# A change to a kernel

A Trainium2 kernel in raw Bass. Each change is traced through the code before it is run; then its result is given, and at the end why.

## The inputs

From the reference program:

~~~python
D_MODEL = 1024
BATCH = 1
SEQ = 512
DEPTH = 2
N_MIXERS = 2
N_ATTN_LAYERS = (DEPTH + 1) // 2
N_RWKV_LAYERS = DEPTH // 2
HEAD_DIM = 64
N_HEADS = D_MODEL // HEAD_DIM
N_META = 16
BLOCK = 128
D_FF = ((-(-8 * D_MODEL // 3)) + 255) // 256 * 256
DECAY_LORA = max(32, int(round(1.8 * D_MODEL ** 0.5 / 32)) * 32)
AAA_LORA = max(32, int(round(1.8 * D_MODEL ** 0.5 / 32)) * 32)
MV_LORA = max(32, int(round(1.3 * D_MODEL ** 0.5 / 32)) * 32)
GATE_LORA = max(32, int(round(0.6 * D_MODEL ** 0.8 / 32)) * 32)
RMS_EPS = 1e-6
GN_EPS = 64e-5
L2_EPS = 1e-12
kernel_name = 'hybrid_stickbreak_rwkv7_block'
_drawn_inputs = setup_inputs
def setup_inputs(seed: int = 0) -> dict:
    key = jax.random.key(seed)
    ks = jax.random.split(key, 32)
    D, H, N, F = D_MODEL, N_HEADS, HEAD_DIM, D_FF
    NA, NR = N_ATTN_LAYERS, N_RWKV_LAYERS
    def nrm(k, shape, scale):
        return jax.random.normal(k, shape, jnp.float32) * scale
    return {
        'x': nrm(ks[0], (BATCH, SEQ, D), 1.0),
        'meta_tokens': nrm(ks[1], (N_META, D), 1.0),
        'attn_norm': 1.0 + nrm(ks[2], (NA, D), 0.05),
        'w_qkv': nrm(ks[3], (NA, D, 3 * D), D ** -0.5),
        'w_o_attn': nrm(ks[4], (NA, D, D), D ** -0.5),
        'rwkv_norm': 1.0 + nrm(ks[5], (NR, D), 0.05),
        'rwkv_mu': jax.random.uniform(ks[6], (NR, 6, D), jnp.float32),
        'w_rkv': nrm(ks[7], (NR, 3, D, D), D ** -0.5),
        'w_o_rwkv': nrm(ks[8], (NR, D, D), D ** -0.5),
        'w0': jax.random.uniform(ks[9], (NR, D), jnp.float32, minval=-6.5, maxval=-1.5),
        'w1': nrm(ks[10], (NR, D, DECAY_LORA), D ** -0.5),
        'w2': nrm(ks[11], (NR, DECAY_LORA, D), DECAY_LORA ** -0.5),
        'a0': nrm(ks[12], (NR, D), 0.1),
        'a1': nrm(ks[13], (NR, D, AAA_LORA), D ** -0.5),
        'a2': nrm(ks[14], (NR, AAA_LORA, D), AAA_LORA ** -0.5),
        'v0': 1.0 + nrm(ks[15], (NR, D), 0.1),
        'v1': nrm(ks[16], (NR, D, MV_LORA), D ** -0.5),
        'v2': nrm(ks[17], (NR, MV_LORA, D), MV_LORA ** -0.5),
        'g1': nrm(ks[18], (NR, D, GATE_LORA), D ** -0.5),
        'g2': nrm(ks[19], (NR, GATE_LORA, D), GATE_LORA ** -0.5),
        'k_k': 0.85 + nrm(ks[20], (NR, D), 0.05),
        'k_a': 1.0 + nrm(ks[21], (NR, D), 0.05),
        'r_k': nrm(ks[22], (NR, H, N), 0.1),
        'ln_x_w': 1.0 + nrm(ks[23], (NR, D), 0.05),
        'ln_x_b': nrm(ks[24], (NR, D), 0.01),
        'ffn_norm': 1.0 + nrm(ks[25], (DEPTH, D), 0.05),
        'w_ffn_in': nrm(ks[26], (DEPTH, D, 2 * F), D ** -0.5),
        'w_ffn_out': nrm(ks[27], (DEPTH, F, D), F ** -0.5),
        'final_norm': 1.0 + nrm(ks[28], (D,), 0.05),
    }
def setup_inputs(seed=0):
    import zlib
    import numpy as np
    out = dict(_drawn_inputs(seed))
    spreads = {}
    factors = {'w1': 2.951,
     'w2': 2.902,
     'a0': 3.776,
     'v0': 72.452,
     'k_k': 2.712,
     'ln_x_w': 2.853,
     'ln_x_b': 8.0,
     'v1': 2.739,
     'v2': 2.753}
    for name, (base, spread) in spreads.items():
        noise = np.random.default_rng([zlib.crc32(name.encode()), seed]).standard_normal(out[name].shape)
        drawn = base * np.exp(spread * noise) if base else spread * noise
        out[name] = jnp.asarray(drawn.astype(out[name].dtype))
    for name, factor in factors.items():
        out[name] = (out[name] * factor).astype(out[name].dtype)
    return out
~~~

## The kernel

This version passes the check below. Parts that the changes do not touch are left out, as marked.

~~~python
import math
import concourse.bass as bass
from concourse import mybir
from concourse.alu_op_type import AluOpType as ALU
from contextlib import ExitStack
F32 = mybir.dt.float32
F32R = mybir.dt.float32r
BF16 = mybir.dt.bfloat16
ACT = mybir.ActivationFunctionType
ds = bass.ds
P = 128
D = 1024
T = 528
# ... lines 14 to 26 left out
C = 64
CHUNKS = -(-T // C)
TP = CHUNKS * C
# ... lines 30 to 98 left out
def split_lo(k, j, kt):
    k.nc.vector.tensor_tensor(k.w_lo[j][:, 0:kt, :], k.raw[j][:, 0:kt, :],
                              k.w_hi[j][:, 0:kt, :].bitcast(F32), ALU.subtract).then_inc(k.lo_ready[j].h, 1)
# ... lines 102 to 135 left out
class Attention:
# ... lines 137 to 288 left out
    def vector(self, dve):
# ... lines 290 to 294 left out
        def low(m):
            dve.wait_ge(self.xh_r.h, m + 1)
            nc.vector.scalar_tensor_tensor(k.x_lo[:, m, :], k.res[:, m, :], gain(m), k.x_hi[:, m, :].bitcast(F32), ALU.mult,
                                           ALU.subtract).then_inc(self.xl_r.h, 1)
# ... lines 299 to 327 left out
        def rest_low(p, hp):
            n = 4 * p + 2 * hp + 1
            dve.wait_ge(self.rhi_r.h, n + 1)
            nc.vector.tensor_tensor(self.part(b.rest_lo[hp], 1), self.part(b.rest[hp], 1),
                                    self.part(b.rest_hi[hp], 1).bitcast(F32), ALU.subtract).then_inc(self.rlo_far.h, 1)
# ... lines 333 to 342 left out
        def sums_low(p, hp):
            dve.wait_ge(self.shi_r.h, 2 * p + hp + 1)
            nc.vector.tensor_tensor(b.sum_lo[hp][:], b.rest[hp][:, 512:SCORES], b.sum_hi[hp][:].bitcast(F32),
                                    ALU.subtract).then_inc(self.slo_r.h, 1)
# ... lines 347 to 367 left out
        for p in range(PAIRS):
# ... lines 369 to 400 left out
            nc.vector.tensor_tensor(b.o_lo[:, p, 0:META], k.psg[:, 1, 0:META], b.o_hi[:, p, 0:META].bitcast(F32), ALU.subtract)
            nc.vector.tensor_tensor(b.o_lo[:, p, META:T], k.psg[:, 0, :], b.o_hi[:, p, META:T].bitcast(F32),
                                    ALU.subtract).then_inc(self.olo_r.h, 1)
            if not last:
                evict(3 * p + 4, 1)
    def gpsimd(self, pool):
# ... lines 407 to 439 left out
        for p in range(PAIRS):
            for hp in range(2):
                n = 4 * p + 2 * hp
                pool.wait_ge(self.rhi_r.h, n + 1)
                nc.gpsimd.tensor_tensor(self.part(b.rest_lo[hp], 0), self.part(b.rest[hp], 0),
                                        self.part(b.rest_hi[hp], 0).bitcast(F32), ALU.subtract).then_inc(self.rlo_near.h, 1)
# ... lines 446 to 457 left out
    def tensor(self, pe, out):
# ... lines 459 to 470 left out
        def products(i, t, c):
            j, out = i % 2, self.banks(i)[c]
            hi, lo = k.x_hi[:, t, c * HALF:c * HALF + HALF], k.x_lo[:, t, c * HALF:c * HALF + HALF]
            for n, (w, x) in enumerate(((k.w_hi[j], hi), (k.w_hi[j], lo), (k.w_lo[j], hi))):
                done = mm(out, w[:, t, :], x, start=t == 0 and n == 0, stop=t == KT - 1 and n == 2)
            if t == KT - 1:
                done.then_inc(self.half_d.h if c == 0 else k.unit_done[j].h, 1)
        def half(i, c, tiles=range(KT)):
# ... lines 479 to 483 left out
            for t in tiles:
                products(i, t, c)
# ... lines 486 to 563 left out
        for t in range(KT + lag):
            if t + ROWS_AHEAD < KT:
                turn(t + ROWS_AHEAD)
            if t < KT:
                pe.wait_ge(self.xl_r.h, t + 1)
                products(0, t, 0)
                products(0, t, 1)
# ... lines 571 to 573 left out
            if t >= lag:
                products(1, t - lag, 0)
                products(1, t - lag, 1)
# ... lines 577 to 659 left out
    s.one, s.five, s.six, s.two = Reused(att.turn_d, 8), Reused(att.z_d, 16), Reused(att.later_d, 16), Reused(att.half_d, 24)
# ... lines 661 to 675 left out
    before = ((FIRST_PAIRS + 1) // 2, FIRST_PAIRS // 2)[pair_set(q)]
# ... lines 677 to 679 left out
    def at(name, shape, offset, dt=F32):
# ... lines 681 to 717 left out
class Mlp:
# ... lines 719 to 763 left out
    def third_low(self, dve):
        k, u = self.k, self.u0 + 2
        dve.wait_ge(k.hi_ready[0].h, u // 2 + 1)
        k.nc.vector.tensor_tensor(self.b.third_lo[:], k.raw[0][:, 0:KT, :], self.b.third_hi[:].bitcast(F32), ALU.subtract)\
# ... lines 768 to 1032 left out
    def low_raw(self, dve, q):
        p = self.b.sets[pair_set(q)]
        self.wait_of(dve, self.s.high_a, q)
        self.k.nc.vector.tensor_tensor(p.lo[:], self.raw(q)[:, 0:3].rearrange("p a t c -> p (a t) c"), p.hi[:].bitcast(F32),
                                       ALU.subtract).then_inc(self.s.low_a.h, 1)
    def low_sums(self, dve, q, which):
# ... lines 1039 to 1041 left out
        self.k.nc.vector.tensor_tensor(p.s_lo[:, part], p.s[:, part], p.s_hi[:, part].bitcast(F32), ALU.subtract)\
# ... lines 1043 to 1049 left out
        same = raw[:, 3:4].to_broadcast([P, 2, KQ, P])
# ... lines 1051 to 1083 left out
    def middle_low(self, dve, c):
        dve.wait_ge(self.mh_r.h, c + 1)
        self.k.nc.vector.tensor_tensor(self.b.mid_lo[:, c % FHALF, self.t0:T], self.b.up[c % 2][:, self.t0:T],
                                       self.b.mid_hi[:, c % FHALF, self.t0:T].bitcast(F32), ALU.subtract).then_inc(self.ml_r.h, 1)
    def input_sum(self, dve, i):
# ... lines 1089 to 1093 left out
        if i in (1, 2):
            dve.wait_ge(s.t.h, s.t.at(4 * self.n + i))
            out, a, x = ((b.ts[:, 1], b.ts[:, 0], b.xq[:, 3]), (b.ts[:, 3], b.ts[:, 1], b.xq[:, 2]))[i - 1]
            self.k.nc.vector.scalar_tensor_tensor(out, a, -1.0, x, ALU.mult, ALU.subtract).then_inc(s.t.h, 1)
        else:
            out, a, x = (b.ts[:, 0], b.xq[:, 0], b.xq[:, 1]) if i == 0 else (b.ts[:, 2], b.xq[:, 3], b.xq[:, 1])
            self.k.nc.vector.tensor_tensor(out, a, x, ALU.subtract).then_inc(s.t.h, 1)
    def low_input(self, dve, i):
# ... lines 1102 to 1104 left out
        self.k.nc.vector.tensor_tensor(q[1], q[2], q[0].bitcast(F32), ALU.subtract).then_inc(s.bl.h, 1)
# ... lines 1106 to 1110 left out
    def vector(self, dve, b):
# ... lines 1112 to 1129 left out
        def low(m):
            dve.wait_ge(self.xh_r.h, m + 1)
            nc.vector.scalar_tensor_tensor(b.x_lo[:, m, self.t0:T], k.res[:, m, self.t0:T], self.gain(m),
                                           b.x_hi[:, m, self.t0:T].bitcast(F32), ALU.mult,
                                           ALU.subtract).then_inc(self.xl_r.h, 1)
# ... lines 1135 to 1485 left out
    def tensor(self, pe, b):
# ... lines 1487 to 1492 left out
        def products(i, rows, x_hi, x_lo, count):
            for c in range(len(self.spans)):
                for t in rows:
                    done = self.part(pe, i, t, x_hi, x_lo, count, c)
            return done
        self.first.finish(pe, self)
        for m in range(3, KT):
            u = begin(m)
            products(m, range(KT), b.o_hi, b.o_lo, KT).then_inc(k.unit_done[u % 2].h, 1)
# ... lines 1502 to 1506 left out
        for i in range(KT, KT + 2 * PLAIN):
# ... lines 1508 to 1519 left out
            else:
                products(i, range(KT), b.x_hi, b.x_lo, KT).then_inc(k.unit_done[u % 2].h, 1)
# ... lines 1522 to 1566 left out
        k, (at, size) = self.k, self.spans[c]
# ... lines 1568 to 1671 left out
        self.nc, self.at, self.end = nc, at, end
# ... lines 1673 to 1676 left out
        at = -(-self.at // 32) * 32
        assert at + size <= self.end, name
        self.at = at + size
# ... lines 1680 to 1687 left out
class Front:
# ... lines 1689 to 1725 left out
    def small_lo(self, dve, n):
        r, width = self.r, self.widths[n]
        dve.wait_ge(self.small_r.h, 2 * n + 1)
        self.k.nc.vector.tensor_tensor(by_width(r.small_lo[n][:], width), repeated(r.small_raw[n], width),
                                       by_width(r.small_hi[n][:].bitcast(F32), width), ALU.subtract).then_inc(self.small_r.h, 1)
# ... lines 1731 to 1781 left out
    def low_half(self, dve, m, c):
        hi, lo = self.dest(m)
        dve.wait_ge(self.hi_r.h, KT * c + m + 1)
        self.k.nc.vector.tensor_tensor(lo[:, self.cols(c)], self.r.tmp[m][:, self.cols(c)], hi[:, self.cols(c)].bitcast(F32),
                                       ALU.subtract).then_inc((self.odd_r if m % 2 else self.even_r).h, 1)
# ... lines 1787 to 1797 left out
    def weights_lo(self, dve, i):
        k, j = self.k, (self.u0 + i) % 2
        if i == V2:
            dve.wait_ge(k.hi_ready[j].h, (self.u0 + i) // 2 + 1)
            k.nc.vector.tensor_tensor(k.w_hi[j][C:P, 0:KT, :], k.raw[j][C:P, 0:KT, :],
                                      k.w_hi[j][C:P, 0:KT, :].bitcast(F32), ALU.subtract).then_inc(k.lo_ready[j].h, 1)
            return
        if i in self.narrow:
            width = self.narrow[i]
            dve.wait_ge(k.hi_ready[j].h, (self.u0 + i) // 2 + 1)
            k.nc.vector.tensor_tensor(by_width(k.w_lo[j][:, 0:KT, :], width), repeated(k.raw[j][:, 0:KT, :], width),
                                      by_width(k.w_hi[j][:, 0:KT, :].bitcast(F32), width), ALU.subtract)\
# ... lines 1810 to 1831 left out
    def low(self, eng, n):
        hi, lo = self.dest(n)
        eng.wait_ge(self.hi_r.h, KT + n + 1)
        eng.tensor_tensor(lo, self.r.tmp[n % AHEAD][:], hi.bitcast(F32), ALU.subtract)\
# ... lines 1836 to 2027 left out
    def vector(self, dve):
# ... lines 2029 to 2036 left out
        def v_evict(m):
            first, out = r.kk_in[:, m, PAD:TP], r.vv[:, m, PAD:TP]
            self.wait_freed(dve, V_UNITS[m] if m else V2)
            nc.vector.tensor_tensor(first, first, out, ALU.subtract).then_inc(self.v_step.h, 1)
# ... lines 2041 to 2045 left out
        def hidden_low(index, rank, ps, done):
            dve.wait_ge(self.hid_h.h, index + 1)
            for at in range(rank, P, 2 * rank):
                part = r.hid_s[at:at + rank, :].rearrange("p (a b) -> p a b", a=2)
                last = nc.vector.tensor_tensor(part, ps[at:at + rank], part.bitcast(F32), ALU.subtract)
# ... lines 2051 to 2059 left out
        def square_low(m):
            q = m % 2
            dve.wait_ge(self.sq_r.h, m + 1)
            nc.vector.tensor_tensor(r.sq_lo[q][:], r.sq[q][:], r.sq_hi[q][:].bitcast(F32), ALU.subtract)\
# ... lines 2064 to 2113 left out
        nc.vector.tensor_tensor(r.hid_s[C:P, :], r.hid[C:P, :], r.hid_s[C:P, :].bitcast(F32), ALU.subtract)\
# ... lines 2115 to 2164 left out
        nc.vector.tensor_tensor(r.n_split[low, :], r.n16[low, :], r.n_split[low, :].bitcast(F32),
                                ALU.subtract).then_inc(self.norm_r.h, 1)
# ... lines 2167 to 2170 left out
        nc.vector.tensor_tensor(r.ghid_lo, r.ghid[:, 0, :], r.ghid_hi[:, 0, :].bitcast(F32), ALU.subtract)
        for at in (G_REST, 3 * G_REST):
            part = slice(at, at + G_REST)
            nc.vector.tensor_tensor(r.ghid_hi[part, 1, :], r.ghid[part, 1, :], r.ghid_hi[part, 1, :].bitcast(F32), ALU.subtract)
# ... lines 2175 to 2196 left out
        at = VECTORS.index(('mu', 0))
# ... lines 2198 to 2425 left out
def chunk_stage(k, r, g2, wo):
    nc = k.nc
    with ExitStack() as tmp:
# ... lines 2429 to 2487 left out
        def steps(eng, step):
            for c in range(CHUNKS):
                step(c, c + 1, c % 2, c + 1 < CHUNKS)
        res_in, g_in, g_split, gate_d, gate_r = (
# ... lines 2492 to 2499 left out
        def sync(sp):
# ... lines 2501 to 2536 left out
            sp.dma_start(r.g_raw[:, 0, :, :], g2.src(0, 0)).then_inc(g_in.h, 16)
            for at in range(0, P, G_REST):
                sp.dma_start(r.g_raw[at:at + G_REST, 1, :, :], g2.src(0, 1)).then_inc(g_in.h, 16)
            keep_low(2)
            sp.wait_ge(inv_in.h, 64)
            for n in range(CHUNKS):
                if 1 < n < CHUNKS - 1:
# ... lines 2544 to 2549 left out
            sp.wait_ge(quad.h, 2 * CHUNKS)
# ... lines 2551 to 2555 left out
        def scalar(act):
# ... lines 2557 to 2576 left out
            def end_decay(n, p):
                nc.scalar.activation(w_end[p][:], r.gs[:, :, ds(n * C + C - 1, 1)], ACT.Exp,
                                     scale=DECAY).then_inc(wend_r.h, 1)
            def gate_out(c):
                act.wait_ge(gate_d.h, c + 1)
                nc.scalar.activation(chunk(r.gs, c), gate_ps.rearrange("p (m c) -> p m c", c=C), ACT.Copy)\
                    .then_inc(gate_r.h, 1)
            def av_out(n, p):
                act.wait_ge(av_d.h, n + 1)
                nc.scalar.activation(av[p][:], a_ps, ACT.Copy).then_inc(av_r.h, 1)
            def step(c, n, q, prep):
                p = 1 - q
                if c + 3 < CHUNKS and c:
                    lower(c + 3)
                if prep:
                    keys_turned(n, p)
                if 0 < c < CHUNKS - 4:
                    decays(c + 4)
                if c + 4 == CHUNKS:
                    act.wait_ge(scaled_p.h, CHUNKS)
                    nc.scalar.activation(bk[(CHUNKS - 1) % 3][:, :, 0, :], chunk(r.kk_in, CHUNKS - 1), ACT.Copy).then_inc(bk_r.h, 1)
                if prep:
                    values_turned(n, p)
                if not prep:
                    act.wait_ge(dx_d.h, level_count(c, 1))
                    unit_hi(k, act, u0, KT)
                act.wait_ge(u_d.h, c + 1)
                nc.scalar.activation(uv[q][C:P, :, :], u_ps[C:P].rearrange("p b (m c) -> p (b m) c", c=C),
                                     ACT.Copy).then_inc(u_r.h, 1)
                if prep:
                    if c > 0:
                        act.wait_ge(state_r.h, c)
                    end_decay(n, p)
                if not prep:
                    unit_hi(k, act, u0 + 1, KT)
                if c:
                    act.wait_ge(y_d.h, c)
                    nc.scalar.activation(chunk(r.xn, c), wy_ps, ACT.Copy).then_inc(y_r.h, 1)
                if c == 0:
                    lower(3)
                    decays(4)
                if prep:
                    act.wait_ge(t_d.h, level_count(n, 1))
                    nc.scalar.activation(quarter[:], t_ps, ACT.Copy).then_inc(quarter_r.h, 1)
                if prep:
                    gate_out(c)
                    av_out(n, p)
            decays(1)
            lower(0)
            keys_turned(0, 0)
            values_turned(0, 0)
            decays(2)
            lower(1)
            lower(2)
            decays(3)
            end_decay(0, 0)
            act.wait_ge(g_in.h, (1 + P // G_REST) * 16)
            nc.scalar.activation(r.g_hi[:], r.g_raw[:], ACT.Copy).then_inc(g_split.h, 1)
            av_out(0, 0)
            steps(act, step)
        def gpsimd(pool):
            def products(n):
                pool.wait_ge(exps.h, n + 1)
                if n >= 3:
                    pool.wait_ge(quad.h, 2 * (n - 2))
                nc.gpsimd.tensor_tensor(bk[n % 3][:, :, 1, :], chunk(r.aa, n), ch.w_inv[:], ALU.mult)
                nc.gpsimd.tensor_tensor(chunk(r.kk_in, n), chunk(r.kk_in, n), ch.w_inv[:], ALU.mult).then_inc(scaled_p.h, 1)
            pool.wait_ge(scaled_v.h, 1)
            front_evicted(pool)
            nc.gpsimd.memset(xt[0][:], 0.0).then_inc(zero_r.h, 1)
            products(1)
            for t in lane_x:
                nc.gpsimd.memset(t[:], 0.0).then_inc(zero_r.h, 1)
            pool.wait_ge(zero_r.h, 3)
            for t in lane_x:
                nc.gpsimd.memset(t[:, 0:W * (W + 1)].rearrange("l (i s) -> l i s", s=W + 1)[:, :, 0:1], 1.0)\
                    .then_inc(zero_r.h, 1)
            nc.gpsimd.memset(ch.state[:], 0.0).then_inc(zero_r.h, 1)
            nc.gpsimd.memset(turned, 0.0).then_inc(zero_r.h, 1)
            products(2)
# ... lines 2657 to 2663 stand in the diff
                dve.wait_ge(exps.h, n + 1)
                nc.vector.tensor_tensor(chunk(r.xn, n), chunk(r.xn, n), ch.w_ext[:, :, 0:C], ALU.mult)
                nc.vector.tensor_tensor(chunk(r.rr, n), chunk(r.rr, n), ch.w_ext[:, :, 1:C + 1], ALU.mult)\
                    .then_inc(scaled_v.h, 1)
            stepped = [0]
            def lane_done(op):
                op.then_inc(lane_step.h, 1)
                stepped[0] += 1
                dve.wait_ge(lane_step.h, stepped[0])
            def block_products(n, w):
                x, many = lane_x[n % 2], W // (2 * w)
                m = lane_m[:].rearrange("l a b c -> l (a b c)")[:, 0:many * w ** 3]
                t = lane_t[:].rearrange("l a b -> l (a b)")[:, 0:many * w * w]
                low21, x11 = blocks(lane_low[n % 2], w, w, 0), blocks(x, w, 0, 0)
                x22, out = blocks(x, w, w, w), blocks(x, w, w, 0)
                parts = m.rearrange("l (g i j c) -> l g i j c", g=many, i=w, j=w)
                sums = t.rearrange("l (g c j) -> l g c j", g=many, c=w)
                def rows_by(a):
                    return a.rearrange("l i (o c) -> l i o c", o=1).broadcast_to([LANES, w, w, w])
                def cols_by(a):
                    return a.rearrange("l c (o j) -> l o j c", o=1).broadcast_to([LANES, w, w, w])
                for g in range(many):
                    last = nc.vector.tensor_tensor(parts[:, g], rows_by(low21[:, g]), cols_by(x11[:, g]), ALU.mult)
                lane_done(last)
                lane_done(nc.vector.tensor_reduce(out=t, in_=m.rearrange("l (o c) -> l o c", c=w), op=ALU.add, axis=mybir.AxisListType.X))
                for g in range(many):
                    last = nc.vector.tensor_tensor(parts[:, g], rows_by(x22[:, g]), cols_by(sums[:, g]), ALU.mult)
                lane_done(last)
                return nc.vector.tensor_reduce(out=out, in_=parts, op=ALU.add, axis=mybir.AxisListType.X, negate=True)
            def small_blocks(n):
                if n == 0:
                    dve.wait_ge(zero_r.h, 7)
                elif n > 1:
                    dve.wait_ge(inv_out.h, 32 * (n - 1))
                dve.wait_ge(lane_in.h, 16 * (n + 1))
                l, x = lane_low[n % 2], lane_x[n % 2]
                t = lane_t[:].rearrange("l a b -> l (a b)")
                pair, x_pair = blocks(l, 1, 1, 0), blocks(x, 1, 1, 0)
                lane_done(nc.vector.tensor_scalar(x_pair[:, :, :, 0], pair[:, :, :, 0], -1.0, None, ALU.mult))
                low21, out = blocks(l, 2, 2, 0), blocks(x, 2, 2, 0)
                x10, x32 = blocks(x, 2, 0, 0)[:, :, 1, 0:1], blocks(x, 2, 2, 2)[:, :, 1, 0:1]
                part = t[:, 0:8].rearrange("l (g i) -> l g i", i=2)
                nc.vector.tensor_scalar(out[:, :, :, 1], low21[:, :, :, 1], -1.0, None, ALU.mult)
                lane_done(nc.vector.tensor_tensor(part, low21[:, :, :, 1], x10.broadcast_to([LANES, 4, 2]), ALU.mult))
                lane_done(nc.vector.scalar_tensor_tensor(out[:, :, :, 0], low21[:, :, :, 0], -1.0, part, ALU.mult, ALU.subtract))
                lane_done(nc.vector.tensor_tensor(part, out[:, :, 0, :], x32.broadcast_to([LANES, 4, 2]), ALU.mult))
                lane_done(nc.vector.tensor_tensor(out[:, :, 1, :], out[:, :, 1, :], part, ALU.add))
                lane_done(block_products(n, 4))
            def last_blocks(n):
                block_products(n, 8).then_inc(inv_r.h, 1)
                dve.wait_ge(inv_r.h, 2 * n + 1)
                nc.vector.tensor_copy(square(lane_xt[n % 2]), square(lane_x[n % 2]).rearrange("l i j -> l j i")).then_inc(inv_r.h, 1)
            def next_t(n):
                dve.wait_ge(t_d.h, level_count(n, 0))
                mask = ch.cross[:].rearrange("p (o g w) -> p o g w", o=1, w=W)
                nc.vector.tensor_tensor(block_cols_of_pairs(turned, W, 1), t_ps.rearrange("p m (g w) -> p m g w", w=W),
                                        mask.broadcast_to([P, KT, HC // W, W]), ALU.mult).then_inc(t_r.h, 1)
            def next_xt(n, p, e):
                dve.wait_ge(dx_d.h, level_count(n, e))
                if e == 1:
                    for rows in (slice(0, HC), slice(C, C + HC)):
                        part = xt[p][rows, :, HC:C]
                        last = nc.vector.tensor_tensor(part, part, dt_ps[rows, :, :], ALU.subtract)
                    last.then_inc(xt_r.h, 1)
                else:
                    part = block_cols_of_pairs(xt[p][:], W, 1)
                    nc.vector.tensor_tensor(part, part, dt_ps.rearrange("p m (g w) -> p m g w", w=W),
                                            ALU.subtract).then_inc(xt_r.h, 1)
            def next_xs(n, p):
                nc.vector.tensor_tensor(xs[p][:, :, 0:W], xs[p][:, :, 0:W], dx_ps[:, :, 0:W], ALU.subtract)\
                    .then_inc(xs_r.h, 1)
            quad_ps = pair_ps.rearrange("p b (m c) -> p b m c", c=2 * C)
            def masks(mask):
                rows, _ = mask.shape
                return mask.rearrange("p (o a c) -> p o a c", o=1, a=1).broadcast_to([rows, 2, KT // 2, C])
            def pairs(half):
                return slice(half * KT // 2, (half + 1) * KT // 2)
            def keys(n, half):
                dve.wait_ge(quad.h, 2 * n + half + 1)
                done = nc.vector.tensor_tensor(akm[0:C, :, :].rearrange("p (b m) c -> p b m c", b=2)[:, :, pairs(half), :],
                                               quad_ps[0:C, :, :, C:2 * C], masks(ch.strict[0:C, :]), ALU.mult)
                if n == 0:
                    done.then_inc(arm_r.h, 1)
            def reads(n, p, half):
                if n == 0:
                    return
                nc.vector.tensor_tensor(arm[p][:].rearrange("p (b m) c -> p b m c", b=2)[:, :, pairs(half), :],
                                        quad_ps[:, :, :, 0:C], masks(ch.incl[:]), ALU.mult).then_inc(arm_r.h, 1)
            def grow(q, c):
                dve.wait_ge(s_d.h, c + 1)
                nc.vector.tensor_tensor(ch.state[:], ch.state[:], s_ps, ALU.add).then_inc(s_step.h, 1)
                dve.wait_ge(s_step.h, c + 1)
                dve.wait_ge(wend_r.h, c + 1)
                nc.vector.tensor_tensor(ch.state[:], ch.state[:], w_end[q][:].broadcast_to([P, KT, C]),
                                        ALU.mult).then_inc(state_r.h, 1)
            def first_step(n, p, q):
                keys(n, 0)
                reads(n, p, 0)
                products(3)
                keys(n, 1)
                reads(n, p, 1)
                grow(q, 0)
# ... lines 2766 to 2777 stand in the diff
            def step(c, n, q, prep):
                p = 1 - q
                dve.wait_ge(av_r.h, c + 1)
                if c:
                    dve.wait_ge(w_d.h, c)
                    nc.vector.scalar_tensor_tensor(wt[:], wy_ps, -1.0, av[q][:], ALU.mult, ALU.subtract)\
                        .then_inc(wt_r.h, 1)
                else:
                    nc.vector.tensor_scalar(wt[:], av[q][:], -1.0, None, ALU.mult).then_inc(wt_r.h, 1)
                    first_step(n, p, q)
                    return
                if not prep:
                    for j in range(2):
                        unit_lo(k, dve, u0 + j, KT)
                if prep:
                    next_t(n)
                if c + 2 < CHUNKS:
                    last_blocks(c + 2)
                if prep:
                    next_xt(n, p, 0)
                    next_xs(n, p)
                    grow(q, c)
                    keys(n, 0)
                    reads(n, p, 0)
                if c + 4 < CHUNKS:
                    products(c + 4)
                if prep:
                    keys(n, 1)
                    reads(n, p, 1)
                    next_xt(n, p, 1)
                if c + 3 < CHUNKS:
                    small_blocks(c + 3)
            products(1)
            keys(0, 0)
            products(2)
            small_blocks(0)
            last_blocks(0)
            keys(0, 1)
            small_blocks(1)
            last_blocks(1)
            steps(dve, step)
        def tensor(pe):
            mm = nc.tensor.matmul
            def settle():
                pe.sem_inc(settled.h, 1)
            def keep(count):
                for i in range(count):
                    mm(k.psg[:, 0, HALF_BANK:2 * HALF_BANK], r.ghid_hi[:, 0, 0:P],
                       r.ghid_hi[:, 0, HALF_BANK:2 * HALF_BANK], start=True, stop=True)
            def l_products(n):
                wait_scaled(pe, n)
                if n > 3:
                    pe.wait_ge(quarter_r.h, n - 3)
                if n:
                    pe.wait_ge(low_r.h, n)
                settle()
                for h, m, rows in heads:
                    last = mm(l_ps[rows, m, :], r.xn[rows, m, n * C:n * C + C], bk[n % 3][rows, m, 1, :],
                              start=True, stop=True)
                last.then_inc(lps.h, 1)
            def wait_keys(n):
                wait_scaled(pe, n)
                if n:
                    pe.wait_ge(bk_r.h, n)
            def turn_bk(n):
                if n:
                    pe.wait_ge(arm_r.h, 2 * n)
                wait_keys(n)
                for m in range(KT):
                    last = nc.tensor.transpose(pair_ps[:, m // 4, (m % 4) * P:(m % 4) * P + P],
                                               bk[n % 3][:, m, :, :].rearrange("p a c -> p (a c)"), k.ident[:])
                last.then_inc(tb_d.h, 1)
            def turn_v(n):
                pe.wait_ge(bkt_r.h, n + 1)
                settle()
                for m in range(KT):
                    last = nc.tensor.transpose(pair_ps[0:C, m // 4, (m % 4) * P:(m % 4) * P + P],
                                               r.vv[:, m, n * C:n * C + C], k.ident[:])
                last.then_inc(tv_d.h, 1)
            def quads(n, half):
# ... lines 2858 to 2870 left out
                if n:
                    pe.wait_ge(xs_r.h, n)
                settle()
                for h, m, rows in heads:
                    last = mm(a_ps[rows, m, :], akm[0:C, at(h), :], uv[p][0:C, at(h), :], start=True, stop=True)
                last.then_inc(av_d.h, 1)
            def times_x(n, p, e):
                if e == 0:
                    pe.wait_ge(inv_in.h, 64 * (n + 2))
                    pe.wait_ge(low_r.h, min(n + 3, CHUNKS))
                else:
                    pe.wait_ge(xt_r.h, level_count(n, 0))
                    pe.wait_ge(t_r.h, n)
                settle()
                for h, m, rows in heads:
                    to = across(rows)
                    if e:
                        last = mm(t_ps[to.start:to.start + HC, m, :], low[n % 3][rows, m, 0:HC], xt[p][rows, m, HC:C],
                                  start=True, stop=True)
                    else:
                        last = mm(t_ps[to, m, :].rearrange("p (g w) -> p g w", w=W), low[n % 3][rows, m, :],
                                  block_cols(xt[p][rows, m, :], W, 1), start=True, stop=True)
                last.then_inc(t_d.h, 1)
            def x_times(n, p, e):
                if e:
                    pe.wait_ge(quarter_r.h, n)
                    pe.wait_ge(xs_r.h, n)
                else:
                    pe.wait_ge(t_r.h, n)
                settle()
                for m in range(KT):
                    for h, _, rows in heads[2 * m:2 * m + 2]:
                        at_x = across(rows)
                        if e:
                            low_rows, at_x = slice(rows.start, rows.start + HC), slice(at_x.start, at_x.start + HC)
                            last = mm(dt_ps[low_rows, m, :], xs[p][at_x, m, 0:HC], quarter[at_x, m, :], start=True, stop=True)
                        else:
                            last = mm(dt_ps[rows, m, :].rearrange("p (g w) -> p g w", w=W), xs[p][at_x, m, :],
                                      block_cols(turned[at_x, m, :], W, 1), start=True, stop=True)
                    if e == 0:
                        for h, _, rows in heads[2 * m:2 * m + 2]:
                            at_x = across(rows)
                            last = mm(dx_ps[at_x, m, 0:W], turned[at_x, m, :], xs[p][at_x, m, 0:W], start=True, stop=True)
                last.then_inc(dx_d.h, 1)
            def chain_w(c, q):
                pe.wait_ge(state_r.h, c)
                if c > 1:
                    pe.wait_ge(y_r.h, c - 1)
                settle()
                for h, m, rows in heads:
                    done = mm(wy_ps[rows, m, :], r.xn[rows, m, c * C:c * C + C], ch.state[rows, m, :], start=True, stop=True)
                done.then_inc(w_d.h, 1)
            def chain_u(c, q):
                pe.wait_ge(wt_r.h, c + 1)
                if c:
                    pe.wait_ge(xt_r.h, level_count(c, 1))
                    pe.wait_ge(s_step.h, c)
                    pe.wait_ge(gate_r.h, c)
                else:
                    pe.wait_ge(inv_in.h, 128)
                settle()
                for h, m, rows in heads:
                    last = mm(u_ps[C:P, h % 2, m * C:m * C + C], xt[q][rows, m, :], wt[rows, m, :], start=True,
                              stop=True)
                last.then_inc(u_d.h, 1)
            def y_state(c):
                for h, m, rows in heads:
                    mm(wy_ps[rows, m, :], ch.state[rows, m, :], r.rr[rows, m, c * C:c * C + C], start=m == 0, stop=True,
                       skip_group_check=True)
            def chain_y(c, q):
                pe.wait_ge(u_r.h, c + 1)
                for h, m, rows in heads:
                    last = mm(wy_ps[rows, m, :], uv[q][:, at(h), :], arm[q][:, at(h), :], start=False, stop=True,
                              skip_group_check=True)
                last.then_inc(y_d.h, 1)
            def chain_s(c, q):
                pe.wait_ge(u_r.h, c + 1)
                for h, m, rows in heads:
                    last = mm(s_ps[rows, m, :], bkt[q][:].rearrange("p m a c -> p m (a c)")[:, m, rows],
                              uv[q][:, at(h), :], start=True, stop=True)
# ... lines 2951 to 2957 stand in the diff
                   skip_group_check=True).then_inc(gate_d.h, 1)
            def step(c, n, q, prep):
                p = 1 - q
                if c == 0:
                    turn_bk(n)
                    keep(8)
                    turn_v(n)
                    keep(8)
                    quads(n, 0)
                    chain_u(c, q)
                    quads(n, 1)
                    chain_s(c, q)
                    l_products(3)
                    keep(8)
                    times_x(n, p, 0)
                    x_times(n, p, 0)
                else:
                    if c + 3 < CHUNKS:
                        l_products(c + 3)
                    if prep:
                        turn_bk(n)
                    chain_w(c, q)
                    if prep:
                        times_x(n, p, 0)
                        turn_v(n)
                    chain_u(c, q)
                    y_state(c)
                    if prep:
                        x_times(n, p, 0)
                        chain_s(c, q)
                        quads(n, 0)
                    chain_y(c, q)
                if prep:
                    times_x(n, p, 1)
                    if c:
                        quads(n, 1)
                    x_times(n, p, 1)
                    gate(c)
                    a_v(n, p)
            pe.wait_ge(k.pads.h, 16)
            front_evicted(pe)
            l_products(0)
            turn_bk(0)
            keep(8)
            turn_v(0)
            l_products(1)
            quads(0, 0)
            quads(0, 1)
            l_products(2)
            keep(44)
            a_v(0, 0)
            steps(pe, step)
        stage = State()
        stage.y_r, stage.quad, stage.zero_r, stage.res_in = y_r, quad, zero_r, res_in
        stage.load_res = load_res
        stage.sync = sync
        stage.scalar = scalar
        stage.gpsimd = gpsimd
        stage.vector = vector
        stage.tensor = tensor
        return stage
def rwkv_arrays(k):
    names = ('r', 'k', 'v', 'w', 'a', 'g')
    r = State()
    r.mus = {n: vcol(k, 'mu', i) for i, n in enumerate(names)}
    r.heads, r.omka, r.omu = k.heads, k.omka, k.omu
    r.ch = State()
    r.ch.mk = k.sem("chunk_masks")
    r.ch.incl, r.ch.strict, r.ch.cross = k.incl, k.strict, k.cross
    area = Area(k.nc, k.high_base, SBUF_END)
    r.base = area.at = -(-area.at // 32) * 32
    r.rows = area.tile("rows", [P, 6, KT, TP])
    r.gs, r.aa, r.rr, r.xn, r.vv, r.kk_in = (r.rows[:, n] for n in range(6))
    r.free = area.at
    first = Area(k.nc, r.free, SBUF_END)
    r.ch.exps = k.sem("c_exps")
    r.ch.scaled_v, r.ch.scaled_p = k.sem("c_scaled_v"), k.sem("c_scaled_p")
    r.ch.w_ext, r.ch.w_inv = first.tile("w_ext", [P, KT, C + 1]), first.tile("w_inv", [P, KT, C])
    r.ch.bk0 = first.tile("bk0", [P, KT, 2, C])
    r.first_end = first.at
# ... lines 3038 to 3067 left out
    r.g_raw = k.nc.alloc_sbuf_tensor_at("g2_raw", [P, 2, KT, P], F32, offset=k.res_base)
    r.g_lo = k.nc.alloc_sbuf_tensor_at("g2_lo", [P, KT, P], F32R, offset=k.res_base)
    r.g_hi = k.nc.alloc_sbuf_tensor_at("g2_hi", [P, 2, KT, P], F32R, offset=k.res_base + 8 * KT * P)
# ... lines 3071 to 3076 left out
class Output:
# ... lines 3078 to 3112 left out
    def vector(self, dve):
# ... lines 3114 to 3132 left out
        def low(m):
            dve.wait_ge(self.xh_r.h, m + 1)
            nc.vector.tensor_tensor(k.x_lo[:, m, META:T], self.fin[m % 2], k.x_hi[:, m, META:T].bitcast(F32), ALU.subtract)\
                .then_inc(self.xl_r.h, 1)
        dve.wait_ge(self.chunks.quad.h, 2 * CHUNKS)
# ... lines 3138 to 3161 left out
    def tensor(self, pe, out):
# ... lines 3163 to 3185 left out
        pe.wait_ge(self.chunks.y_r.h, CHUNKS - 1)
# ... lines 3187 to 3212 left out
~~~

## The check

Each version is built for the chip and then run in the instruction-level simulator with its race detector on. The run must end, and the outputs must be finite and agree with the reference within bounds. A version can fail by a data race, a semaphore race, a deadlock, NaN or inf, wrong values, a read of memory that it has not written, or a refusal by the build. The simulator fills memory that was never written with NaN and refuses most reads of bytes that still belong to an earlier tile.

## Change 1, to the kernel above

~~~diff
--- before.py
+++ after.py
@@ -2657,7 +2657,13 @@
             nc.gpsimd.tensor_scalar(r.center, k.heads[:], -1.0 / HD, None, ALU.mult).then_inc(zero_r.h, 1)
             pool.wait_ge(zero_r.h, 8)
             nc.gpsimd.tensor_tensor(r.center, r.center, k.ident[:], ALU.add).then_inc(zero_r.h, 1)
-            for n in range(3, CHUNKS):
+            products(3)
+            pool.wait_ge(g_split.h, 1)
+            nc.gpsimd.tensor_tensor(r.g_lo[:], r.g_raw[:, 0], r.g_hi[:, 0].bitcast(F32), ALU.subtract).then_inc(g_split.h, 1)
+            pool.wait_ge(g_split.h, 2)
+            nc.gpsimd.tensor_tensor(r.g_hi[C:P, 1], r.g_raw[C:P, 1], r.g_hi[C:P, 1].bitcast(F32),
+                                    ALU.subtract).then_inc(g_split.h, 1)
+            for n in range(4, CHUNKS):
                 products(n)
         def vector(dve):
             def products(n):
@@ -2766,12 +2772,8 @@
                 small_blocks(2)
                 last_blocks(2)
                 next_t(n)
-                dve.wait_ge(g_split.h, 1)
-                nc.vector.tensor_tensor(r.g_lo[:], r.g_raw[:, 0], r.g_hi[:, 0].bitcast(F32), ALU.subtract)
                 next_xt(n, p, 0)
                 next_xs(n, p)
-                nc.vector.tensor_tensor(r.g_hi[C:P, 1], r.g_raw[C:P, 1], r.g_hi[C:P, 1].bitcast(F32),
-                                        ALU.subtract).then_inc(g_split.h, 1)
                 products(4)
                 next_xt(n, p, 1)
                 small_blocks(3)
@@ -2951,7 +2953,7 @@
                 last.then_inc(s_d.h, 1)
             def gate(m):
                 if m == 0:
-                    pe.wait_ge(g_split.h, 2)
+                    pe.wait_ge(g_split.h, 3)
                 for a, (w, x) in enumerate(((r.g_hi[:, 0], r.ghid_hi[:, 0]), (r.g_hi[:, 0], r.ghid_lo), (r.g_lo, r.ghid_hi[:, 0]))):
                     mm(gate_ps, w[:, m, :], x[:, META:T], start=a == 0, stop=False, skip_group_check=True)
                 mm(gate_ps, r.g_hi[:, 1, m, :], r.ghid_hi[:, 1, META:T], start=False, stop=True,
~~~

### Trace

1. The diff, hunk by hunk.
- Hunk 1, `gpsimd`: `products(3)` is peeled out of the loop. Two subtractions follow, one writing `r.g_lo[:]` and one writing `r.g_hi[C:P, 1]`, behind `g_split` waits of 1 and 2, each adding 1. The loop now starts at 4.
- Hunk 2, `first_step` on VectorE: the same two subtractions and `dve.wait_ge(g_split.h, 1)` are removed.
- Hunk 3, `gate(0)` on TensorE: the `g_split` wait goes from 2 to 3.

2. Bytes per partition, with KT = 8, P = 128, C = 64, CHUNKS = 9.
- `g_raw` is [P, 2, 8, 128] fp32 at `res_base`, bytes 0 to 8191. `g_raw[:, 0]` is 0 to 4095 and `g_raw[:, 1]` is 4096 to 8191.
- `g_lo` is [P, 8, 128] F32R at `res_base`, bytes 0 to 4095, so it aliases `g_raw[:, 0]`.
- `g_hi` starts at 8·8·128 = 8192 and runs to 16383.
The first subtraction therefore works in place: element i of `g_lo` lies on element i of `g_raw[:, 0]`. The second reads `g_raw[64:128, 1]` and rewrites `g_hi[64:128, 1]` in place. No allocation changes.

3. Who writes the inputs first? The sync queue loads `g_raw[:, 0]` once and `g_raw[at:at + G_REST, 1]` for each `at`, each with `.then_inc(g_in.h, 16)`. ScalarE runs `act.wait_ge(g_in.h, (1 + P // G_REST) * 16)`, the full count, then copies all of `g_raw` to `g_hi` with `.then_inc(g_split.h, 1)`. GpSimd's `pool.wait_ge(g_split.h, 1)` follows that copy, which follows the loads. Both inputs are written before the read. ScalarE's read of `g_raw[:, 0]` is also complete before `g_lo` overwrites those bytes.

4. Values of `g_split`. ScalarE's copy gives 1. The `g_lo` subtraction, behind the wait for 1, gives 2. The `g_hi` subtraction, behind the wait for 2, gives 3. Can a wait be met by a different increment? Each increment waits on the one before, so each value has one source. `pe.wait_ge(g_split.h, 3)` covers both subtractions, and `gate(0)` reads `g_hi[:, 0]`, `g_lo` and `g_hi[:, 1]` after it. Later `gate(m)` calls stand behind that wait on the TensorE queue. The old total of 2 had one silent subtraction; now both increment, so 3 agrees.

5. Neighbours on GpSimd. The Trainium skill, "GPSIMD Engine Reference", warns that consecutive Pool instructions are no barrier between the Q7 cores. Before the new block, `products(3)` touches `bk[0]`, `aa`, `kk_in` and `w_inv`. After it, `products(4)` touches `bk[1]` and the same arrays. `aa` and `kk_in` come from `Area(k.nc, k.high_base, ...)` and `w_inv` from `Area(k.nc, r.free, ...)`, and not from `res_base`; the allocation of `bk` is not printed. The two subtractions touch disjoint bytes: 0–4095 with 8192–12287, against 4096–8191 with 12288–16383. They are separated by the wait for 2 in any case.

6. Can GpSimd's new wait close a cycle? GpSimd blocks on `g_split >= 1` after `products(3)` and before `products(4)`. ScalarE reaches the copy after `decays(1)`, `lower(0)`, `keys_turned(0, 0)`, `values_turned(0, 0)`, `decays(2)`, `lower(1)`, `lower(2)`, `decays(3)` and `end_decay(0, 0)`.
- The bodies of `decays` and `lower` are not printed.
- `products(4)` on GpSimd needs `exps >= 5`, which by the count `n + 1` comes from `decays(4)`. That call stands in step c = 0, after the copy in ScalarE's order.
- So nothing before the copy can depend on GpSimd's `products(4)` or later, or the old code would hang. The new wait for 1 is already implied by the wait that `products(4)` carries.
- `products(3)` waits `quad >= 2`, produced by `quads(0, 0)` and `quads(0, 1)`, and it stands before the new wait as it stood before `products(4)`.

7. TensorE's side. `gate(0)` comes at the end of step 0 and now needs GpSimd past `products(3)`. That call needs `exps >= 4` from `decays(3)`, in ScalarE's prologue, and `quad >= 2`, from TensorE's prologue. Both precede `gate(0)`. `l_products(3)` earlier in step 0 already has `wait_scaled(pe, 3)` and reads `bk[0][..., 1, :]`, which `products(3)` writes. The loads of `g_raw` stand on the sync queue before `sp.wait_ge(inv_in.h, 64)` and are unchanged. There is no cycle.

8. What goes with the removed block? VectorE loses `dve.wait_ge(g_split.h, 1)`, which placed the rest of its stream after ScalarE's prologue up to the copy. Step 0 on VectorE opens with `dve.wait_ge(av_r.h, c + 1)`. The first `av_r` increment comes from `av_out(0, 0)`, issued after the copy. The Trainium skill, "TensorE: Matmul & The Clock Gate", gives ScalarE's queue as strict FIFO. `grow(q, 0)` has its own `wend_r` wait. The instructions that followed the removed wait have their own waits or inherit them: `next_xt` waits on `dx_d`, `next_xs` stands behind that wait, and `products(4)` waits on `exps`. TensorE loses something too. `g_split >= 2` used to place `gate(0)` after VectorE's `next_xt(1, p, 0)` and `next_xs(1, p)`, which read `dt_ps` and `dx_ps`. Could `gate(0)` now write `gate_ps` while they read? Before `gate(0)`, `times_x(n, p, 1)` waits `xt_r >= level_count(1, 0)` and `t_r >= 1`, and `x_times(n, p, 1)` waits `xs_r >= 1`. Those waits keep the order.

9. Later writers of `res_base`. The residual reload (`load_res`, `res_in`) is in lines left out. It must follow the gate matmuls that read `g_lo` and `g_hi` there. All of those follow `g_split >= 3`, so the subtractions finish earlier by the same chain.

10. Legality on GpSimd. All operands are in SBUF, so the PSUM ban is not touched. Inputs are F32, with `g_hi` bitcast to F32, and the outputs are F32R tiles. Does GpSimd accept an F32R output? The Trainium skill does not say for compute instructions. The attention stage prints `nc.gpsimd.tensor_tensor(self.part(b.rest_lo[hp], 0), ..., b.rest_hi ... .bitcast(F32), ALU.subtract)`, the same hi/lo form, and its bitcast suggests an F32R pair. The allocation of `rest_lo` is left out, so this is support and not proof. The second subtraction spans partitions 64 to 127 on all three operands, which are cores 4 to 7, and its free shape is [8, 128]. Values are the same fp32 subtraction as before. Any lock on the port shared with VectorE costs time only.

11. Weighing. The semaphore chain has one source per value, no cycle appears, and the orders lost on VectorE and TensorE are held by other printed waits. The riskiest new access is GpSimd's in-place write of `g_lo` over `g_raw[:, 0]`. It is closed before by `pool.wait_ge(g_split.h, 1)` and after by `pe.wait_ge(g_split.h, 3)`. A small residue remains in the build's handling of an F32R output on GpSimd from partition 64. The version is expected to pass.

Verdict before the run: it passes the check (chance of passing: 88 in 100).

### Result

The version failed with a data race.

~~~text
RaceCondition: Serialization hazard (Pool instruction with Q7 core 0 reading SBUF partitions 64-79 then Pool instruction with Q7 core 4 reading SBUF partitions 64-79): the earlier instruction is Pool instruction #107 and engine Pool is only synchronized with Pool instructions through #106 when the current instruction issues; two Q7 cores both reading, or both writing, the same 16 SBUF partitions at the same time can corrupt data and hang the Pool engine (seen on trn2 hardware). Make the Pool engine wait for the earlier instruction's completion before it issues the current one.
Earlier instruction:
I-6888 :  PL TensorTensor wait:S[g2_split]>=2 out=[dt.float32r@g2_hi_108_set+132096:[[2048, 64], [1, 1024]]] in=[dt.float32@g2_raw_106_set+132096:[[2048, 64], [1, 1024]], dt.float32@g2_hi_108_set+132096:[[2048, 64], [1, 1024]]] op=AluOpType.subtract  update:S[g2_split]++1
Current instruction:
I-6891 :  PL TensorTensor wait:S[c_quad]>=4 out=[dt.float32@bk_late_170_set+64:[[2048, 128], [128, 8], [1, 64]]] in=[dt.float32@rows_77_set+4864:[[27648, 128], [576, 8], [1, 64]], dt.float32@w_inv_79_set:[[512, 128], [1, 512]]] op=AluOpType.mult 
~~~

## Trying a fix

The earlier instruction, I-6888 (#107), is the second new subtraction: offset 132096 = 64·2048 + 1024 is `g_raw[C:P, 1]`, with 64 partitions. Pool counts cores from the operand's start partition, so core 0 reads partitions 64-79; step 10's cores 4 to 7 are wrong. The current instruction, I-6891, is the first product of `products(4)`: 4864 = 4608 + 4·64 is `aa` at chunk 4. It starts at partition 0, so core 4 reads 64-79. Its waits do not cover #107; `pool.wait_ge(g_split.h, 2)` reaches only #106. The added partial subtraction set this off. The repair must hold `products(4)` until #107 completes. The third `g_split` increment signals that, so one wait before the loop suffices and covers every later Pool instruction. The two subtractions already have such a wait between them.

~~~diff
--- before.py
+++ after.py
@@ -2664,4 +2664,5 @@
             nc.gpsimd.tensor_tensor(r.g_hi[C:P, 1], r.g_raw[C:P, 1], r.g_hi[C:P, 1].bitcast(F32),
                                     ALU.subtract).then_inc(g_split.h, 1)
+            pool.wait_ge(g_split.h, 3)
             for n in range(4, CHUNKS):
                 products(n)
~~~

The wait for 3 needs #107's own increment, so no core can still be in the partial subtraction when `products(4)` issues. Nothing adds to `g_split` afterwards, no count changes, and the increment comes from earlier Pool work, so no cycle arises. No memory is added. A second fault may have been hidden: an order VectorE lost with its `g_split` wait, or a left-out user of `res_base`. The printed waits make that unlikely. Chance of passing: 90 in 100.

The patched version passed the check.

The run confirms that one wait before the loop ends the reported overlap and that no second fault hid behind it; the patched version was not run on a chip. The patch cures the fault: the subtraction on `r.g_hi[C:P, 1]` completes before `products(4)` issues. It gives up only the overlap of those two, and both subtractions stay on GpSimd. The printed lines of this stage show no further place to mend.

## Why change 1 failed

The rule that decides the case comes from the message: two Q7 cores must not both read, or both write, the same 16 partitions at once. It compares partitions, not bytes, so disjoint arrays do not help.

Before the change this subtraction ran on VectorE, and no printed Pool instruction of this stage carried a partition offset, so each partition kept its core. The message reports corruption and hangs on trn2; neither version was run on a chip.

The trace in hindsight. Step 5 looked at the right neighbours and closed the matter with the wrong test. It cited the warning that Pool instructions are no barrier between cores, then compared only arrays and bytes. "They are separated by the wait for 2 in any case" covers the two subtractions, not the second subtraction against `products(4)`.

Step 10 assumed, for an instruction that starts at partition 64, the mapping of one that starts at partition 0.

The printed code showed the exposure: `C:P` on a Pool instruction, followed by a 128-partition Pool instruction with no `g_split` wait between them.

Step 11 named the wrong riskiest access. Its doubt about an F32R output was no fault: the patched version keeps those outputs and passes. The byte ranges of step 2 and the `g_split` counts of step 4 hold.

To carry over. When an instruction moved onto GpSimd starts at a partition other than 0, check that a completion wait or an explicit drain separates it from the Pool instructions before and after it in which a different Q7 core reads partitions that it reads, or writes partitions that it writes. Disjoint bytes do not close that check.
